# A change to a kernel

A Trainium2 kernel in Tile. Each change is traced through the code before it is run; then its result is given, and at the end why.

## The inputs

From the reference program:

~~~python
D_MODEL = 1024
BATCH = 1
SEQ = 128
DEPTH = 2
DEC_BATCH = 1
DEC_SEQ = 512
PAST_LEN = 128
GRID_W = 64
N_MIXERS = 2
N_ATTN_LAYERS = (DEPTH + 1) // 2
N_REC_LAYERS = DEPTH // 2
N_HEADS = 16
N_KV_HEADS = 4
HEAD_DIM = D_MODEL // N_HEADS
AXIS_DIM = HEAD_DIM // 2
ATTN_WIDTH = N_HEADS * HEAD_DIM
KV_WIDTH = N_KV_HEADS * HEAD_DIM
Q_BLOCK = 128
ROPE_THETA = 10000.0
REC_EXPAND = 128
N_REC_HEADS = D_MODEL // REC_EXPAND
REC_DK = REC_EXPAND
REC_DV = D_MODEL // N_REC_HEADS
REC_KEY_WIDTH = N_REC_HEADS * REC_DK
REC_VAL_WIDTH = N_REC_HEADS * REC_DV
CHUNK = 16
NORM_EPS = 1e-6
LN_EPS = 1e-5
DEEPNORM_ALPHA = (2.0 * DEPTH) ** 0.25
DEEPNORM_BETA = (8.0 * DEPTH) ** -0.25
kernel_name = "hybrid_gqa_hgrn2_diffusion_step"
_drawn_inputs = setup_inputs
def setup_inputs(seed: int = 0) -> dict:
    key = jax.random.key(seed)
    ks = jax.random.split(key, 20)
    f32 = jnp.float32
    attn_in_w = 2 * ATTN_WIDTH + 2 * KV_WIDTH
    rec_in_w = 3 * REC_KEY_WIDTH + 2 * REC_VAL_WIDTH
    return {
        'x_prompt': jax.random.normal(ks[0], (BATCH, SEQ, D_MODEL), f32),
        'x_sample': jax.random.normal(ks[1], (DEC_BATCH, DEC_SEQ, D_MODEL), f32),
        'cache_k': jax.random.normal(ks[2], (DEC_BATCH, N_ATTN_LAYERS, PAST_LEN, N_KV_HEADS, HEAD_DIM), f32),
        'cache_v': jax.random.normal(ks[3], (DEC_BATCH, N_ATTN_LAYERS, PAST_LEN, N_KV_HEADS, HEAD_DIM), f32),
        'state_rec': 0.5 * jax.random.normal(ks[4], (DEC_BATCH, N_REC_LAYERS, 2, N_REC_HEADS, REC_DK, REC_DV), f32),
        'c': jax.random.normal(ks[5], (DEC_BATCH, D_MODEL), f32),
        'c_ctx': jax.random.normal(ks[6], (D_MODEL,), f32),
        'ada_w': 0.3 * D_MODEL ** -0.5 * jax.random.normal(ks[7], (DEPTH, D_MODEL, 3 * D_MODEL), f32),
        'ada_b': 0.02 * jax.random.normal(ks[8], (DEPTH, 3 * D_MODEL), f32),
        'attn_w_in': D_MODEL ** -0.5 * jax.random.normal(ks[9], (N_ATTN_LAYERS, D_MODEL, attn_in_w), f32),
        'attn_q_gain': 1.0 + 0.05 * jax.random.normal(ks[10], (N_ATTN_LAYERS, HEAD_DIM), f32),
        'attn_k_gain': 1.0 + 0.05 * jax.random.normal(ks[11], (N_ATTN_LAYERS, HEAD_DIM), f32),
        'attn_w_out': DEEPNORM_BETA * ATTN_WIDTH ** -0.5 * jax.random.normal(ks[12], (N_ATTN_LAYERS, ATTN_WIDTH, D_MODEL), f32),
        'rec_w_in': D_MODEL ** -0.5 * jax.random.normal(ks[13], (N_REC_LAYERS, D_MODEL, rec_in_w), f32),
        'rec_lower_bounds': 0.1 * jax.random.normal(ks[14], (DEPTH, 2, REC_KEY_WIDTH), f32),
        'rec_norm_gain': 1.0 + 0.05 * jax.random.normal(ks[15], (N_REC_LAYERS, REC_DV), f32),
        'rec_w_out': DEEPNORM_BETA * REC_VAL_WIDTH ** -0.5 * jax.random.normal(ks[16], (N_REC_LAYERS, REC_VAL_WIDTH, D_MODEL), f32),
        'ln_gain': 1.0 + 0.05 * jax.random.normal(ks[17], (DEPTH, D_MODEL), f32),
        'ln_bias': 0.02 * jax.random.normal(ks[18], (DEPTH, D_MODEL), f32),
    }
def setup_inputs(seed=0):
    import zlib
    import numpy as np
    out = dict(_drawn_inputs(seed))
    spreads = {}
    factors = {'cache_k': 8.0,
     'cache_v': 8.0,
     'state_rec': 8.0,
     'attn_q_gain': 8.0,
     'attn_w_out': 5.79,
     'rec_norm_gain': 28.04}
    for name, (base, spread) in spreads.items():
        noise = np.random.default_rng([zlib.crc32(name.encode()), seed]).standard_normal(out[name].shape)
        drawn = base * np.exp(spread * noise) if base else spread * noise
        out[name] = jnp.asarray(drawn.astype(out[name].dtype))
    for name, factor in factors.items():
        out[name] = (out[name] * factor).astype(out[name].dtype)
    return out
~~~

## The kernel

This version passes the check below. Parts that the changes do not touch are left out, as marked.

~~~python
import math
from collections import deque
from contextlib import ExitStack, nullcontext
import numpy as np
import concourse.bass as bass
import concourse.tile as tile
from concourse import mybir
from concourse._compat import with_exitstack
F32 = mybir.dt.float32
F32R = mybir.dt.float32r
U8 = mybir.dt.uint8
AF = mybir.ActivationFunctionType
ALU = mybir.AluOpType
AX = mybir.AxisListType
P = 128
# ... lines 16 to 51 left out
class Side:
    def __init__(self, *items):
        self.items = list(items)
    def step(self):
        while self.items:
            ready = self.items[0][2:]
            if ready and not ready[0]():
                return False
            try:
                next(self.items[0][1])
                return True
            except StopIteration:
                self.items.pop(0)
        return False
    def until(self, name):
        while any(i[0] == name for i in self.items):
            assert self.step()
    def finish(self):
        while self.step():
            pass
def weave(main, side, ratio):
    acc = 0.0
    for _ in main:
        acc += ratio() if callable(ratio) else ratio
        while acc >= 1.0:
            acc -= 1.0
            side.step()
class Lane:
    def __init__(self):
        self.t, self.due, self.gens = 0.0, 0.0, deque()
    def add(self, gen):
        self.gens.append([gen, self.t])
    def step(self):
        gen, start = self.gens[0]
        gap = next(gen, None)
        if gap is None:
            self.gens.popleft()
            self.due = self.t
        elif start is None:
            self.due = max(self.due, self.t - SLIP) + gap
        else:
            self.due = max(self.t, start + gap)
            self.gens[0][1] = None
    def advance(self, dt):
        self.t += dt
        while self.gens and self.t >= self.due:
            self.step()
    def finish(self, left=0):
        while len(self.gens) > left:
            self.step()
def drain(gen):
    for _ in gen:
        pass
@with_exitstack
def hybrid_step(ctx: ExitStack, tc: tile.TileContext, a: dict, o: dict):
    nc = tc.nc
    PSUM = bass.MemoryType.PSUM
    def pool(name, bufs, **kw):
        return tc.tile_pool(name=name, bufs=bufs, **kw)
    const = ctx.enter_context(pool("const", 1))
    tiny = ctx.enter_context(pool("tiny", 4))
# ... lines 113 to 134 stand in the diff
    nc.scalar.dma_start(small, a["small"])
    sel = small[:, 16:18]
    adab = view(small, 18, [[3 * KT, 2], [KT, 3], [1, KT]])
    sil = const.tile([P, KT, 32], F32, name="sil")
    nc.vector.memset(sil, 0.0)
    warm = const.tile([P, 1], F32, name="warm")
    nc.scalar.activation(warm, sil[:, 0, 31:32], AF.Silu)
    nc.scalar.activation(sil[:, :, 0:2], view(small, 0, [[2, KT], [1, 2]]), AF.Silu)
    ident = const.tile([P, P], F32, name="ident")
    nc.vector.tensor_scalar(adab[:, :, 1, :], adab[:, :, 1, :], 1.0, None, ALU.add)
    identr = const.tile([P, P], F32R, name="identr")
    eps = const.tile([P, 1], F32, name="eps")
    nc.vector.memset(eps, NORM_EPS)
    mhalf = const.tile([P, NKV * TT], F32, name="mhalf")
    nc.vector.memset(mhalf, -0.5)
    gcol = [const.tile([P, 2 * KT], F32, name=f"gcol{i}") for i in range(2)]
    gated = [dram.tile([1, 2 * D], F32, name=f"gated{i}") for i in range(2)]
    shsc = [const.tile([P, 2, KT, 2], F32, name=f"shsc{i}") for i in range(2)]
    def rsqrt(out, in_, scale, eps):
        n = in_.shape[-1]
        t = tiny.tile([P, NKV * TT], F32, tag="rs", name="rs_t")
        nc.vector.tensor_scalar(t[:, :n], in_, scale, eps, ALU.mult, ALU.add)
        nc.gpsimd.tensor_tensor(out, t[:, :n], mhalf[:, :n], ALU.pow)
    ahead = deque()
    order = deque()
    def load(dst, src):
        ins = nc.sync.dma_start(dst, src)
        if len(order) >= len(rest) - 8:
            tc.keep_in_program_order(ins)
    def load_parts(dst, src, n):
        w = dst.shape[-1] // n
        for i in range(n):
            load(dst[:, i * w:(i + 1) * w], src[:, i * w:(i + 1) * w])
    def pump():
        while order:
# ... lines 170 to 182 left out
            ahead.append((src, raw))
# ... lines 184 to 197 left out
    def wtile(shape, dt, tag, name):
        ring = rings[turn[tag] % len(rings)]
        turn[tag] += 1
        return ring.tile(shape, dt, tag=tag, name=name)
    class Weights:
        def __init__(self, name, c, engs=None):
            self.h, self.l = [], []
            for i in range(2):
                hi = wtile([P, 1024], F32R, tag="whi", name="whi")
                lo = wtile([P, 1024], F32R, tag="wlo", name="wlo")
                split_piece(hi, lo, (name, c, i), engs and engs[i])
                self.h.append(hi[:].rearrange("p (k n) -> p k n", k=4))
                self.l.append(lo[:].rearrange("p (k n) -> p k n", k=4))
# ... lines 211 to 214 left out
    def take(src):
        pump()
        got, raw = ahead.popleft()
        assert got == src, (got, src)
        return raw
    rowp = ctx.enter_context(pool("rowp", 2))
    def ada_part(ps, i, raw, first=0, queued=False):
        for q in range(4):
            ins = nc.tensor.matmul(ps[32 * q:32 * q + 32, :CW], sil[:, 4 * i + q, :], raw[:, q * CW:(q + 1) * CW],
                                   start=(i == first), stop=(i != first))
            if queued and q == 0:
                tc.keep_in_program_order(ins)
        pump()
    def ada_mms(ps, layer, c, i):
        ada_part(ps, i, take((f"ada_w{layer}", c, i)))
    def ada_whole(ps, c):
        raw = take(("ada_w0", c))
        for i in range(2):
            ada_part(ps, i, raw[:, i * 1024:(i + 1) * 1024], 0, True)
    def ada_row(ps):
        row = rowp.tile([P, CW], F32, tag="row", name="row")
        nc.vector.tensor_copy(row, ps[:, :CW])
        return row
    def ada_out(layer, c, row):
        part, c4 = divmod(c, 4)
        lead = layer == 0 and part < 2
        ps = bank1("adaps2")
        for j in range(2):
            ins = nc.tensor.matmul(ps[:, 2 * j:2 * j + 2], row[:, j * P:(j + 1) * P], sel, start=True, stop=True)
            if lead and j == 0:
                tc.keep_in_program_order(ins)
        src = ps[:, :4].rearrange("p (a b) -> p a b", a=2)
        first = layer * 3 * KT + (c if lead else part * KT + 2 * c4)
        bias = view(small, 18 + first, [[KT if lead else 1, 2], [0, 2]])
        if lead:
            nc.vector.tensor_tensor(shsc[0][:, :, c, :], src, bias, ALU.add)
            return None
        if part < 2:
            nc.vector.tensor_tensor(shsc[layer][:, part, 2 * c4:2 * c4 + 2, :], src, bias, ALU.add)
            return None
        nc.vector.tensor_tensor(view(gcol[layer], 2 * c4, [[1, 2], [KT, 2]]), src, bias, ALU.add)
        return (lambda: gate_row(layer)) if c4 == 3 else None
# ... lines 257 to 264 left out
    def ada_gen(chunks):
        todo, last = None, None
        for l, c in chunks:
            ps = bank1("adaps")
            both = [take((f"ada_w{l}", c, i)) for i in range(2)]
            for i in (1, 0):
                ada_part(ps, i, both[i], 1)
            yield
            if last:
                last()
            last = todo and ada_out(*todo)
            yield
            todo = (l, c, ada_row(ps))
        if last:
            last()
        if todo:
            last = ada_out(*todo)
            yield
            if last:
                last()
                yield
# ... lines 286 to 307 left out
    PIECES = [(nh, i) for nh in range(2) for i in range(4)]
    OUT1 = [(nh, i) for i in range(4) for nh in range(2)]
    ADA = [(0, 8 + i) for i in range(4)] + [(1, i) for i in range(12)]
    ADA_AT = (0,) + ADA_CUT + (len(ADA),)
    ADA_B = [ADA[ADA_AT[n]:ADA_AT[n + 1]] for n in range(4)]
    def ada_pieces(part):
        return [p for l, c in part for p in pieces(f"ada_w{l}", c)]
    FIRST = set()
    for c in (0, 6, 7, 8, 9):
        order.extend(pieces("attn_w_in", c))
    for c in range(3):
        order.extend(pieces("attn_w_in", c + 1))
        order.extend(ada_pieces(ADA_B[c]))
    order.extend(("attn_w_out",) + p for p in PIECES[:2])
    order.extend(ada_pieces(ADA_B[3]))
    order.extend(("attn_w_out",) + p for p in PIECES[2:])
    order.extend(("rec_w_in", h, i) for h in range(RH) for i in range(5))
    order.extend(("rec_w_out", nh, i) for nh, i in OUT1)
    src = ("rec_w_out",) + OUT1[0]
    order.remove(src)
    order.insert(order.index(("rec_w_in", RH - 1, 3)), src)
    rest = list(order)
    gate = [None, None]
    left = ctx.enter_context(ExitStack())
    right = ctx.enter_context(ExitStack())
    def lpool(name, bufs):
        return left.enter_context(pool(name, bufs))
    def rpool(name, bufs):
        return right.enter_context(pool(name, bufs, side="right"))
    hp = lpool("hp", 1)
    hhi = hp.tile([P, KT, NT], F32R, tag="hhi", name="hhi")
    hlo = hp.tile([P, KT, NT], F32R, tag="hlo", name="hlo")
    gsp = lpool("gsp", 1)
    h32 = gsp.tile([P, KT, NT], F32, tag="gs", name="h32")
    gate[0] = gsp.tile([P, 2, D], F32, tag="gate", name="gate0")
    qtab = rpool("qtab", 1)
    cosq = qtab.tile([P, TS, HD], F32, name="cosq")
    sinq = qtab.tile([P, TS, HD], F32, name="sinq")
    gains = qtab.tile([P, 2, HD], F32, name="gains")
    qg, kg = gains[:, 0], gains[:, 1]
    r0 = ExitStack()
    raw0 = r0.enter_context(pool("raw0", 2, side="right"))
    pq = ExitStack()
    prep = pq.enter_context(pool("prep", 1))
# ... lines 352 to 358 stand in the diff
    def bank_any(name):
        if not pop:
            return bank1(name)[:]
        n = spin[0] % 6
        spin[0] += 1
        if n < 2:
            return bank2(name)[:, 0, :]
        return pop[0].tile([P, 512], F32, tag="po", name=name)[:] if n == 2 else bank1(name)[:]
    rtab = wa.enter_context(pool("rtab", 1))
    wpa = wa.enter_context(pool("wpa", 2))
    rings[:] = [wpb, wpa]
    cosk = rtab.tile([P, TS, HD], F32, name="cosk")
    sink = rtab.tile([P, TS, HD], F32, name="sink")
    with pool("xin", 1) as xin:
        idle = xin.tile([P, P], F32, name="idle")
        nc.gpsimd.memset(idle, 0.0)
        rope = xin.tile([P, 2, TS, HD], F32, name="rope")
        ck = prep.tile([P, CW], F32, tag="ck", name="ck")
        order.clear()
        lead = []
        for ft in range(KT):
            lead.append(("ada_w0", ft))
            if ft % 2 == 0 and ft:
                lead.append(("attn_kv", 0, ft // 2))
            lead.append(("load", h32[:, ft, :], a["xT"][:, ft, :]))
            if ft == 0:
                lead.append(("attn_kv", 0, 0))
            lead += {5: [("load", rope, a["rope"]), ("load", gains, a["gains"]), ("load", ident, a["ident"])],
                     6: [("load", ck, a["cache_k"])]}.get(ft, [])
        FIRST = {src for src in lead if src[0] != "load"}
        order.extend(lead + rest)
        def tables():
            nc.vector.tensor_copy(identr, ident)
            nc.vector.tensor_scalar(qg, qg, 1.0 / math.sqrt(HD), None, ALU.mult)
            for t, r, g in ((cosq, 0, qg), (sinq, 1, qg), (cosk, 0, kg), (sink, 1, kg)):
# ... lines 394 to 401 left out
        ps_idle = bank1("idle")
# ... lines 403 to 409 left out
        def kv_tiles():
            hi = wtile([P, 1024], F32R, tag="whi", name="kvhi")
            lo = wtile([P, 1024], F32R, tag="wlo", name="kvlo")
            wkv.append((hi, lo))
# ... lines 414 to 417 left out
        def lead_in_tile():
            pin = tc.keep_in_program_order
            hi, lo = kv_tiles()
            raw = take(("attn_kv", 0, 0))
# ... lines 422 to 458 left out
        for ft in range(KT):
            if ft == 1:
                kv_mms(0, range(3))
            ps = bank1("adaps")
# ... lines 463 to 465 left out
            row = ada_row(ps)
# ... lines 467 to 472 left out
            ada_out(0, ft, row)
# ... lines 474 to 487 left out
    r0.close()
# ... lines 489 to 510 left out
    def rms_apply(ps, n, rstd, off=0):
# ... lines 512 to 568 left out
            c0 = (tt0 + i) * P
            nc.scalar.copy(X[:, :, c0:c0 + P], pt[:].rearrange("p (a b) -> p a b", a=4))
        return back
    def tok_unit(w, tt0, n, name):
        ps = bank1(name)
        for i in range(n):
            yield from tok_gen(ps[:, i * CW:(i + 1) * CW], w, tt0 + i, hhi, hlo)
        return ps
    def q_gen(c, X):
        w = Weights("attn_w_in", c, (nc.vector, nc.vector))
        yield
        yield
        pend = None
        for tt0, n in UNITS:
            ps = yield from tok_unit(w, tt0, n, "qmm")
            rstd = rms_stat(ps, n)
            yield
            if pend:
                for i in range(pend[1]):
                    pend[0](i)
                    yield
            else:
                yield
            yield
            qn = rms_apply(ps, n, rstd)
            r = rope_apply(qn, tt0, n, cosq, sinq, qg)
            yield
            pend = (q_split(r, tt0, n, c % 2, X, bank1), n)
        yield
        yield
        yield
        for i in range(pend[1]):
            pend[0](i)
            yield
    xq = [rpool("xq0", 1)]
# ... lines 604 to 611 stand in the diff
        ws = {0: first_w}
        def settle():
            while backs:
                backs.popleft()()
        rk = rtab.tile([P, NKV * TT], F32, name="rk")
        def k_stats():
            ss = rtab.tile([P, NKV * TT], F32, name="ssk")
            for tt0, m in UNITS:
                t = kr[tt0] = rtab.tile([P, m * CW], F32, tag=f"kr{tt0}", name="kr")
                for i in range(m):
                    nc.scalar.activation(t[:, i * CW:(i + 1) * CW], acc[tt0 + i][:, :CW], AF.Square)
                nc.vector.tensor_reduce(ss[:, NKV * tt0:NKV * (tt0 + m)], t[:].rearrange("p (h d) -> p h d", d=HD), AX.X, ALU.add)
            rsqrt(rk, ss, 1.0 / HD, NORM_EPS)
        def k_norm():
            for tt0, m in UNITS:
                for i in range(m):
                    tt = tt0 + i
                    nc.vector.tensor_tensor(view(kr[tt0], i * CW, [[HD, NKV], [1, HD]]),
                                            acc[tt][:, :CW].rearrange("p (h d) -> p h d", d=HD),
                                            view(rk, NKV * tt, [[1, NKV], [0, HD]]), ALU.mult)
        def k_rope(n):
            tt0, m = UNITS[n]
            rope_apply(kr[tt0], tt0, m, cosk, sink, kg, kr[tt0])
            if tt0 == TS:
                nc.gpsimd.dma_start(o["new_k"], kr[tt0])
        def k_split(n):
            tt0, m = UNITS[n]
            backs.append(split_k(kr[tt0], m, P * (tt0 + 1)))
        def v_job(tt):
            (nc.scalar.copy, nc.vector.tensor_copy)[tt % 2](vv[:, tt + 1, :], acc[tt][:, CW:])
            if tt == TS:
                nc.gpsimd.dma_start(o["new_v"], vv[:, tt + 1, :])
        rq = rtab.tile([P, NKV * TT], F32, name="rq")
        def q_stats():
            ss = rtab.tile([P, NKV * TT], F32, name="ssq")
# ... lines 647 to 649 left out
        def q_job(n):
# ... lines 651 to 653 left out
            backs.append(lambda: [back(i) for i in range(m)])
        nc.gpsimd.dma_start(vv[:, 0, :], a["cache_v"])
        ws[6] = Weights("attn_w_in", 6, LEAD_LO)
        w = ws.pop(0)
        q0, kr = [], {}
        for n, (tt0, m) in enumerate(UNITS):
# ... lines 660 to 662 left out
            q0.append(ps)
# ... lines 664 to 673 left out
        later = [lambda n=n: q_job(n) for n in range(3)] + [lambda: backs.append(split_k(ck, 1, 0))]
        later += [lambda n=n: k_split(n) for n in range(3)]
        step = 0
        for ch in range(6, 10):
            if ch < 9:
                ws[ch + 1] = Weights("attn_w_in", ch + 1, LEAD_LO)
            w = ws.pop(ch)
            for mt in range(2):
                for j, (t0, t1) in enumerate(HALVES):
# ... lines 683 to 686 left out
                    if step % 2 or not later:
                        settle()
                    if step % 2 and later:
                        later.pop(0)()
# ... lines 691 to 699 left out
    later = []
    def defer(n, fn):
        if n == 0:
            fn()
        else:
            later.append([n, fn])
    def tick():
        due = [f for f in later if f[0] <= 1]
        later[:] = [f for f in later if f[0] > 1]
        for f in later:
            f[0] -= 1
        for _, fn in due:
            fn()
# ... lines 713 to 722 left out
    def prob_tile(name):
        ring = [p for p, n in probs for _ in range(n)]
        nprob[0] += 1
        p = ring[nprob[0] % len(ring)]
        return p.tile([P, NT], F32, tag="p", name=name, bufs=dict(probs)[p])
    def prompt_unit(c):
        st = {}
        def front():
            X = Xs[c]
            psc = bank2("pscp")
# ... lines 733 to 736 left out
            p = st["p"] = prob_tile("pp")
# ... lines 738 to 750 left out
        def trans():
            pt = bank1("ptp")
            for h in range(4):
                s = (h % 2 * 2 + h // 2) * P
                nc.tensor.transpose(pt[:, s:s + P], st["p"][:, h * P:(h + 1) * P], ident)
            st["s"] = keep_pt(pt, 512, nc.scalar.copy)
        def apply():
            pot = pop[0].tile([P, 512], F32, tag="po", name="potp")
            av_mms(pot, 5, c, [st["s"][:, j * CW:(j + 1) * CW] for j in range(2)], True, True)
            av_out(pot, gs[:, 2 * c:2 * c + 2, 512:])
        return c, [front], [trans, lambda: None], apply
    live = {}
    front_of = [0]
    back_of = [0]
    def sample_unit(c, h, qh):
        j = h % 2
        ps, pts = {}, {}
        def front(i):
            sc = bank2("sc")
# ... lines 770 to 781 left out
        def trans(k0, m):
            pt = bank1("pt")
# ... lines 784 to 790 left out
        def pair():
            mine = {k: live.pop(k) for k in list(live)}
            def apply():
                pot = pop[0].tile([P, 512], F32, tag="po", name="pot")
# ... lines 795 to 801 left out
    def att_gen(side):
        units = []
        for c in range(4):
            units.append(prompt_unit(c))
            units += [sample_unit(c, 2 * pr + j, qh) for pr in range(2) for qh in range(2) for j in range(2)]
        AHEAD = 2
        def fronts(u):
            if u >= len(units):
                return []
            c, fr = units[u][:2]
            front_of[0] = c
            side.until(f"q{c}")
            return list(fr)
        def run(f):
            f()
            tick()
        for u in range(AHEAD):
            for f in fronts(u):
                run(f)
                yield
        pending = []
        def flush():
            while pending:
                run(pending.pop(0))
                yield
        for u, (c, _, back, end) in enumerate(units):
            fr = fronts(u + AHEAD)
            for n, b in enumerate(back):
                run(b)
                yield
                if n == 1:
                    yield from flush()
                if n and fr:
                    run(fr.pop(0))
                    yield
            for f in fr:
                run(f)
                yield
# ... lines 840 to 848 stand in the diff
    wa.close()
    rings[:] = [wpb]
    sm = rpool("sm", 4)
    probs.append((sm, 4))
    xq.append(rpool("xq1", 1))
    lbr = const.tile([P, 2, 2, RH], F32, name="lbr")
    tc.keep_in_program_order(nc.scalar.dma_start(lbr, a["lb"]))
    lbt = const.tile([P, 2, RH], F32, name="lbt")
    omlb = const.tile([P, 2, RH], F32, name="omlb")
    mx = const.tile([P, 2, RH], F32, name="mx")
    nc.vector.tensor_tensor(mx, lbr[:, 0], lbr[:, 1], ALU.max)
    for i in range(2):
        nc.vector.tensor_tensor(lbr[:, i], lbr[:, i], mx, ALU.subtract)
    nc.scalar.activation(lbr, lbr, AF.Exp)
    nc.vector.tensor_tensor(mx, lbr[:, 0], lbr[:, 1], ALU.add)
    nc.vector.reciprocal(mx, mx)
    for i in range(2):
        nc.vector.tensor_tensor(lbr[:, i], lbr[:, i], mx, ALU.mult)
    nc.vector.tensor_tensor(lbt, lbr[:, 0], lbr[:, 1], ALU.add)
    nc.vector.tensor_tensor(lbt, lbt, lbr[:, 0], ALU.subtract)
    nc.vector.tensor_scalar(omlb, lbt, -1.0, 1.0, ALU.mult, ALU.add)
    wo = {}
    def wo_gen(layer, pieces, wpool):
        for nh, i in pieces:
            hi = wpool.tile([P, 1024], F32R, tag=f"wohi{nh}{i}", name="wohi")
            lo = wpool.tile([P, 1024], F32R, tag=f"wolo{nh}{i}", name="wolo")
            wo[nh, i] = tuple(t[:].rearrange("p (k n) -> p k n", k=2) for t in (hi, lo))
            split_piece(hi, lo, ("attn_w_out" if layer == 0 else "rec_w_out", nh, i), nc.vector)
            yield
    def split_act(dst_hi, dst_lo, src, eng=None):
        nc.scalar.copy(dst_hi, src)
        (eng or nc.vector).tensor_tensor(dst_lo, src, dst_hi.bitcast(F32), ALU.subtract)
    def split_gs(ks):
        for k in ks:
            split_act(hhi[:, k, :], hlo[:, k, :], gs[:, k, :])
            yield
    ws = ExitStack()
    woa, wr = [], []
    def prefetch_gen():
        wb.close()
        pq.close()
        wr.append(lpool("wr", 2))
        woa.append(ws.enter_context(pool("woa", 1)))
        yield from wo_gen(0, PIECES[:2], woa[0])
    def q_next(c):
        Xs[c] = xq[c % 2].tile([P, 4, NT], F32R, tag="X", name=f"X{c}")
        yield from q_gen(c, Xs[c])
    def mixed(q, ada):
        owed = 0.0
        for _ in q:
            yield
            owed += MIX
            while owed >= 1.0:
                owed -= 1.0
                if next(ada, True) is None:
                    yield
        yield from ada
    for c in range(1, 4):
        side.items.append((f"q{c}", mixed(q_next(c), ada_gen(ADA_B[c - 1])), lambda c=c: front_of[0] >= c - 1))
    side.items.append(("w", prefetch_gen()))
    def last_gen(ada):
        splits = split_gs(range(6))
        for n, _ in enumerate(ada):
            yield
            if n % 2:
                next(splits, None)
        yield from splits
# ... lines 916 to 927 stand in the diff
    lnp = cs.enter_context(pool("lnp", 1, side="right"))
    wob = cs.enter_context(pool("wob", 1, side="right"))
    def out_mms(ps, tt, nh, ghi, glo, ks=range(KT), cols=slice(0, 512), queued=False):
        t = slice(tt * P, (tt + 1) * P)
        for k in ks:
            hi, lo = (w[:, k % 2, cols] for w in wo[nh, k // 2])
            ins = nc.tensor.matmul(ps, ghi[:, k, t], hi, start=(k == 0), stop=False)
            if queued and k == ks[0]:
                tc.keep_in_program_order(ins)
            nc.tensor.matmul(ps, ghi[:, k, t], lo, start=False, stop=False)
            nc.tensor.matmul(ps, glo[:, k, t], hi, start=False, stop=(k == KT - 1))
    class Norm:
        def __init__(self, layer, tt, ps=None, parts=2):
            self.layer, self.tt, self.w = layer, tt, D // parts
            self.two_pass = layer == 1 and tt < TS
            if layer == 0:
                ps = bank2("outp")
            self.ps = ps and [ps[:, nh, :] for nh in range(2)]
            if layer == 0:
                self.x = lnp.tile([P, D], F32, tag="x", name="x", bufs=2)
                nc.gpsimd.dma_start(self.x, xd[tt])
            else:
                self.x = resid.pop(tt)
            self.y = lnp.tile([P, D], F32, tag="y", name="y", bufs=2)
            self.st = tiny.tile([P, parts, 6], F32, tag=f"st{parts}", name="st")
        def part(self, n, ps):
            s = slice(n * self.w, (n + 1) * self.w)
            y = self.y[:, s]
            g = gate[self.layer][:, 1 if self.tt == TS else 0, s]
            nc.vector.tensor_tensor(y, ps, g, ALU.mult)
            nc.vector.scalar_tensor_tensor(y, self.x[:, s], ALPHA, y, ALU.mult, ALU.add)
            if not self.two_pass:
                nc.vector.bn_stats(self.st[:, n, :], y)
        def finish(self):
# ... lines 962 to 967 left out
            nc.vector.bn_aggr(mv, self.st[:].rearrange("p a b -> p (a b)"))
            rsqrt(rstd, mv[:, 1:2], 1.0, LN_EPS)
            for nh in range(2):
                s = slice(nh * 512, (nh + 1) * 512)
                if self.layer == 0:
                    nc.vector.tensor_scalar(y[:, s], y[:, s], mv[:, 0:1], rstd, ALU.subtract, ALU.mult)
                else:
                    nc.vector.scalar_tensor_tensor(x[:, s], y[:, s], mv[:, 0:1], lng[:, s], ALU.subtract, ALU.mult)
                    nc.vector.scalar_tensor_tensor(x[:, s], x[:, s], rstd, lnb[:, s], ALU.mult, ALU.add)
                    (nc.sync, nc.scalar)[nh].dma_start(yd[self.tt][:, s], x[:, s])
# ... lines 978 to 1000 left out
    def h1_tile(tt, y):
        s = 1 if tt == TS else 0
        pt = bank2("h1t")
# ... lines 1004 to 1006 left out
        for nh in range(2):
            h = lnp.tile([P, 512], F32, tag="h", name="h1", bufs=2)
            for f in range(4):
                ft = 4 * nh + f
                src, dst = pt[:, nh, f * P:(f + 1) * P], h[:, f * P:(f + 1) * P]
# ... lines 1012 to 1016 left out
            f = slice(4 * nh, 4 * nh + 4)
# ... lines 1018 to 1021 left out
    def proj_gen(h, H, first):
        loc, wvg = {}, []
        def tiles():
            H["A"] = g2.tile([P, 4 * NT], F32, tag="A", name="A")
# ... lines 1026 to 1038 left out
        def load_q(i, spare=None):
            w = load(i + 2, spare)
            loc[i] = [bank2("rps")] + [t.rearrange("p (k n) -> p k n", k=KT) for t in w]
        def load_vg(spare):
            for i in range(2):
                wvg.append([t.rearrange("p (k n) -> p k n", k=4) for t in load(i, spare if i else None)])
        def vg_mms(tt):
            if tt % 4 == 0:
                loc["vg", tt // 4] = bank2("vgps")
# ... lines 1048 to 1090 left out
            nc.scalar.activation(halves(s2[:]), pv, AF.Sigmoid, scale=-1.0)
            nc.scalar.activation(A[:, ko:ko + NT], s2, AF.Copy, scale=om)
            with tc.high_priority() if h == RH - 1 and d else nullcontext():
                nc.vector.tensor_tensor(A[:, qo:qo + NT], q, T[:, fo:fo + NT], ALU.mult)
            if d == 1:
                kd = loc["kd"] = g1.tile([P, NT], F32, tag="s2", name="kd")
                nc.vector.tensor_tensor(kd, A[:, KF:KF + NT], A[:, KB:KB + NT], ALU.add)
        load_vg(None if first else gsp)
        if first:
            yield 0.0
        else:
            load_q(0)
        for tt in range(TS):
            yield from vg_mms(tt)
        if first:
            load_q(0, g2)
        yield from vg_mms(TS)
        lane.finish(1)
        tiles()
        evac_vg()
        for i in range(3):
            if i:
                load_q(i)
            yield from mms(i, 0)
            yield from mms(i, 1)
            evac(i)
        H["q"], H["kd"] = loc["q"], loc["kd"]
        yield 0.0
    lane = Lane()
    H = {}
    first = proj_gen(0, H, True)
    next(first)
    norms = {}
    for tt, nh in ((0, 0), (1, 0), (0, 1), (1, 1), (2, 0), (2, 1), (3, 0), (3, 1), (4, 0), (4, 1)):
        if nh == 0:
            norms[tt] = Norm(0, tt)
        out_mms(norms[tt].ps[nh], tt, nh, hhi, hlo)
        with tc.high_priority() if tt < 2 else nullcontext():
            norms[tt].part(nh, norms[tt].ps[nh])
        if nh == 1:
            with tc.high_priority() if tt == TS else nullcontext():
                norms[tt].finish()
            if tt > 1:
                h1_tile(tt - 1, norms[tt - 1].y)
            elif tt == 1:
                h1_tile(0, norms[0].y)
    for n in range(8):
        if n == 4:
            h1_tile(TS, norms[TS].y)
        next(first)
    cs.close()
    ws.close()
    ghi = hp.tile([P, KT, NT], F32R, tag="hhi", name="ghi")
    glo = hp.tile([P, KT, NT], F32R, tag="hlo", name="glo")
    cs = ExitStack()
    g2 = cs.enter_context(pool("g2", 2, side="right"))
    gx = ExitStack()
    g1 = gx.enter_context(pool("g1", 1, side="right"))
    ngain = h1p.tile([P, 1], F32, name="ngain")
    nc.scalar.dma_start(ngain, a["norm_gain"])
    masks = h1p.tile([P, 5, 32], U8, name="masks")
    mst = g1.tile([P, 5, 32], F32, tag="kt", name="mst")
    nc.scalar.dma_start(mst, a["masks"])
    nc.vector.tensor_copy(masks, mst)
    held = []
    def gla_gen(h, H, last=False):
        A, T, v, g = H["A"], H["T"], H["v"], H["g"]
        S = g1.tile([P, 2, TS, P], F32, tag="S", name="S")
        nc.scalar.dma_start(S[:, 0, 0, :], a["state"][0, h])
        nc.scalar.dma_start(S[:, 1, TS - 1, :], a["state"][1, h])
        Tb = g1.tile([P, NT], F32, tag="Tb", name="Tb")
        cur, nxt = T, Tb
        def kcopy(w, tag):
            nb = NT // (2 * w)
# ... lines 1165 to 1208 left out
        for lev in (0, 2, 4):
# ... lines 1210 to 1218 left out
            pair = bank2("lv")
# ... lines 1220 to 1223 left out
            else:
                wider = pair if last else bank2("lw")
# ... lines 1226 to 1259 left out
        kp = bank2("kp")
# ... lines 1261 to 1266 left out
        sp = bank2("sp")
# ... lines 1268 to 1282 left out
        op = bank2("op")
# ... lines 1284 to 1290 left out
        on = g1.tile([P, NT], F32, tag="on", name="on")
# ... lines 1292 to 1303 left out
        pt = bank2("oT")
# ... lines 1305 to 1312 left out
        if h == RH - 2:
            held.append(low)
# ... lines 1315 to 1317 left out
    class Residual:
        def __init__(self):
            self.todo = deque((n, tt) for n in range(4) for tt in range(TT))
            self.live = []
            self.gb = None
        def load(self, n, tt):
# ... lines 1324 to 1329 left out
            t = g1.tile([P, CW], F32, tag="rx", name="rx", bufs=2)
            pin(nc.gpsimd.dma_start(t, x1d[tt][:, c]))
            self.live.append((t, x1a[tt][:, c]))
        def step(self):
            pin = tc.keep_in_program_order
            for t, dst in self.live:
                pin(nc.gpsimd.tensor_tensor(t, t, self.gb[0], ALU.mult))
                pin(nc.gpsimd.tensor_tensor(t, t, self.gb[1], ALU.add))
                pin(nc.gpsimd.dma_start(dst, t))
            self.live = []
            for _ in range(2):
                if self.todo and not (self.live and self.todo[0][1] == 0):
                    self.load(*self.todo.popleft())
    residual = Residual()
    outs = {}
    wh = lpool("wh", 1)
    whole = []
    def wo_tiles(n):
        if n == 0:
            w = gsp.tile([P, 2, 1024], F32R, tag="gate", name="w1")
            return [w[:, 0, :], w[:, 1, :]]
        if n == 1:
            return [wr.tile([P, 1024], F32R, tag=t, name=t)[:] for t in ("whi", "wlo")]
        if n == 2:
            return [wh.tile([P, 1024], F32R, name=f"wh{i}")[:] for i in range(2)]
        if n == 3:
            return [wh.tile([P, 1024], F32R, name="wh2")[:], g2.tile([P, 1024], F32R, tag="T", name="wh3")[:]]
        if n == 4:
            for pl, t, nm in ((gsp, "gs", "w2"), (h1p, "h1lo", "w3")):
                w = pl.tile([P, 5, 1024], F32R, tag=t, name=nm)
                whole.extend([w[:, i, :], w[:, i + 1, :]] for i in (0, 2))
        return whole[n - 4]
    def wo_split(n):
        hi, lo = wo_tiles(n)
        split_piece(hi, lo, ("rec_w_out",) + OUT1[n], nc.vector, n > 3)
        wo[OUT1[n]] = tuple(t.rearrange("p (k n) -> p k n", k=2) for t in (hi, lo))
    def out_part(tt, ks):
        if tt not in outs:
            outs[tt] = bank2("outp")
        for k in ks:
            for nh in range(2):
                out_mms(outs[tt][:, nh, :], tt, nh, ghi, glo, [k], queued=(k, nh) == (ks[0], 0))
    for h in range(RH):
        H = {} if h else H
        for n, dt in enumerate(proj_gen(h, H, False) if h else first):
            lane.advance(dt)
            if h == RH - 1 and n in (12, 19, 20, 21):
                wo_split((12, 19, 20, 21).index(n))
        if h == RH - 1:
            out_part(0, (0, 1))
            out_part(1, (0,))
        lane.add(gla_gen(h, H, h == RH - 1))
    while residual.todo or residual.live:
        residual.step()
    while len(lane.gens) > 2:
        lane.step()
    assert len(lane.gens) == 2
    def tail_gen():
        yield
        out_part(1, (1,))
        lane.finish(1)
        out_part(0, (2,))
        yield
        out_part(0, (3,))
        out_part(1, (2, 3))
        gate[1] = g2.tile([P, 2, D], F32, tag="A", name="gate1")
        gate_load(1)
        yield
        held.pop()()
        yield
        out_part(2, (0, 1))
        yield
        wo_split(4)
        yield
        out_part(2, (2, 3))
        wo_split(5)
        yield
# ... lines 1407 to 1409 left out
        out_part(1, (4,))
        yield
        wo_split(7)
        out_part(0, (5,))
        out_part(1, (5,))
        yield
        out_part(2, (4, 5))
        out_part(0, (6,))
        out_part(1, (6,))
        yield
        out_part(2, (6,))
        yield
    resid = {}
    def load_resid(tt):
        resid[tt] = rawp.tile([P, D], F32, tag="raw", name="x1")
        tc.keep_in_program_order(nc.gpsimd.dma_start(resid[tt], x1a[tt]))
    for tt in range(3):
        load_resid(tt)
    side = Side(("t", tail_gen()))
    weave(lane.gens[-1][0], side, SIDE_T)
    side.finish()
    gx.close()
    ls = ExitStack()
    lnp = ls.enter_context(pool("lnp1", 1, side="right"))
    ln1 = g2.tile([P, 2, D], F32, tag="A", name="ln1")
    lng, lnb = ln1[:, 0, :], ln1[:, 1, :]
    for t, nm in ((lng, "ln_g"), (lnb, "ln_b")):
        nc.scalar.dma_start(t, a[nm][1:2, :].to_broadcast((P, D)))
    for tt in range(TT):
        parts = 4 if tt == TS else 2
        norm = Norm(1, tt, outs.get(tt), parts)
        if tt in outs:
            for nh in range(2):
                out_mms(norm.ps[nh], tt, nh, ghi, glo, [KT - 1])
            for nh in range(2):
                norm.part(nh, norm.ps[nh])
        else:
            w = D // parts
            for n in range(parts):
                nh, c = divmod(n * w, 512)
                ps = bank2("outp")[:, 0, :w]
                out_mms(ps, tt, nh, ghi, glo, cols=slice(c, c + w))
                norm.part(n, ps)
        norm.finish()
        if tt + 3 < TT:
            load_resid(tt + 3)
    ls.close()
# ... lines 1457 to 1463 stand in the diff
    rows = np.repeat(np.arange(n // GRID_W, dtype=np.float32), GRID_W)
    cols = np.tile(np.arange(GRID_W, dtype=np.float32), n // GRID_W)
    ax = HD // 2
    inv = (1.0 / (np.float32(ROPE_THETA) ** (np.arange(0, ax, 2, dtype=np.float32) / np.float32(ax)))).astype(np.float32)
    ar, ac = rows[:, None] * inv[None, :], cols[:, None] * inv[None, :]
    cos = np.cos(np.concatenate([ar, ar, ac, ac], axis=-1))
    sin = np.sin(np.concatenate([ar, -ar, ac, -ac], axis=-1))
    rope = np.stack([cos, sin]).astype(np.float32).reshape(2, TS, P, HD).transpose(2, 0, 1, 3)
    sel = np.zeros((P, 2), np.float32)
    for q in range(4):
        sel[32 * q + np.arange(2), np.arange(2)] = 1.0
    i, j = np.arange(P)[:, None] % 32, np.arange(32)[None, :]
    masks = [i == j] + [(i // (2 * h) == j // (2 * h)) & (i // h != j // h) for h in (2, 4, 8, 16)]
    masks = np.stack(masks, axis=1).astype(np.float32)
    return {"ident": np.eye(P, dtype=np.float32), "rope": rope, "sel": sel, "masks": masks}
def _chunks(w, c=CW):
    k, n = w.shape
    return w.reshape(k // P, P, n // c, c).transpose(2, 1, 0, 3).reshape(n // c, P, -1)
def _layout(inputs):
    g = {k: np.asarray(v) for k, v in inputs.items()}
    r = _constants()
    r["xs"], r["xp"] = g["x_sample"][0], g["x_prompt"][0]
    x = np.concatenate([r["xs"], r["xp"]])
    r["xT"] = x.reshape(NT, KT, P).transpose(2, 1, 0)
    cond = np.stack([g["c"][0], g["c_ctx"]]).reshape(2, KT, P).transpose(2, 1, 0)
    w0 = g["ada_w"][0]
    w0 = np.concatenate([w0[:, :2 * D].reshape(D, 2, KT, P).transpose(0, 2, 1, 3).reshape(D, 2 * D), w0[:, 2 * D:]], axis=1)
    r["ada_w0"], r["ada_w1"] = _chunks(w0), _chunks(g["ada_w"][1])
    adab = g["ada_b"].reshape(2, 3, KT, P).transpose(3, 0, 1, 2)
    r["small"] = np.concatenate([cond.reshape(P, -1), r.pop("sel"), adab.reshape(P, -1)], axis=1)
    r["attn_w_in"], r["attn_w_out"] = _chunks(g["attn_w_in"][0]), _chunks(g["attn_w_out"][0], 512)
    r["rec_w_out"] = _chunks(g["rec_w_out"][0], 512)
    w = _chunks(g["rec_w_in"][0], P).reshape(5, RH, P, KT, P)
    vg = np.stack([w[3], w[4]], axis=3).reshape(RH, P, 2 * D)
# ... lines 1498 to 1506 left out
    return {k: np.ascontiguousarray(v) for k, v in r.items()}
def kernel(**inputs):
    import concourse.bacc as _bacc
    from concourse.bass_utils import run_bass_kernel_spmd as _run
    nc = _bacc.Bacc("TRN2", target_bir_lowering=False, num_devices=1, dynamic_dma_scratch_size=4096)
    arrays, a, o = {}, {}, {}
    for name, v in _layout(inputs).items():
        arrays[f"in_{name}"] = v
        a[name] = nc.dram_tensor(f"in_{name}", v.shape, mybir.dt.from_np(v.dtype), kind="ExternalInput").ap()
    for name, shape in _OUTS.items():
# ... lines 1517 to 1524 left out
~~~

## The check

Each version is built for the chip and then run in the instruction-level simulator with its race detector on. The run must end, and the outputs must be finite and agree with the reference within bounds. A version can fail by a data race, a semaphore race, a deadlock, NaN or inf, wrong values, a read of memory that it has not written, or a refusal by the build. The simulator fills memory that was never written with NaN and refuses most reads of bytes that still belong to an earlier tile. Tile gives a tile its slot at its first write; tiles of one tag take their slots in the order in which the code first writes them, while other ready work may be reordered; a deadlock over slots is found when the kernel is built.

## Change 1, to the kernel above

~~~diff
--- before.py
+++ after.py
@@ -113,22 +113,18 @@
     rawp = ctx.enter_context(pool("rawp", 6))
     dram = ctx.enter_context(pool("dram", 1, space=bass.MemoryType.DRAM))
     pools = {}
+    turns = [0]
     def bank2(name):
-        return pools["b2"].tile([P, 2, 512], F32, tag="b2", name=name)
+        ring = [pools[k] for k in ("b2", "b2b") if k in pools]
+        turns[0] += 1
+        return ring[turns[0] % len(ring)].tile([P, 2, 512], F32, tag="b2", name=name)
     def bank1(name):
         if "b1" not in pools:
             return bank2(name)[:, 0, :]
         return pools["b1"].tile([P, 512], F32, tag="b1", name=name)
-    class Phase:
-        def __init__(self, n2, n1):
-            self.st = ExitStack()
-            if n2:
-                pools["b2"] = self.st.enter_context(pool("b2", n2, space=PSUM))
-            pools.pop("b1", None)
-            if n1:
-                pools["b1"] = self.st.enter_context(pool("b1", n1, space=PSUM))
-        def close(self):
-            self.st.close()
+    banks = ctx.enter_context(ExitStack())
+    ph = banks.enter_context(ExitStack())
+    pools["b1"] = ph.enter_context(pool("b1", 3, space=PSUM))
     blk = tc.block(name="lead", schedule_with_timeline_sim=True)
     blk.__enter__()
     small = const.tile([P, 66], F32, name="small")
@@ -352,7 +348,6 @@
     wb = ExitStack()
     wpb = wb.enter_context(pool("wpb", 2))
     wa = ExitStack()
-    ph = Phase(0, 3)
     pst = ExitStack()
     pacc = pst.enter_context(pool("pacc", 1, space=PSUM))
     spin = [0]
@@ -604,8 +599,8 @@
     Xs = {0: xq[0].tile([P, 4, NT], F32R, tag="X", name="X0")}
     def open_rest():
         pst.close()
-        pools["b2"] = ph.st.enter_context(pool("b2", 2, space=PSUM))
-        pop.append(ph.st.enter_context(pool("pop", 1, space=PSUM)))
+        pools["b2"] = banks.enter_context(pool("b2", 2, space=PSUM, side="right"))
+        pop.append(ph.enter_context(pool("pop", 1, space=PSUM)))
     pop = []
     def lead_in(att):
         backs = deque()
@@ -840,9 +835,8 @@
             back_of[0] = c
             if end:
                 pending.append(end if len(back) == 2 else end())
-        yield from flush()
-        while later:
-            tick()
+        ending.extend(pending)
+    ending = []
     side = Side()
     att = att_gen(side)
     lead_in(att)
@@ -916,12 +910,18 @@
     side.items.append(("a", last_gen(ada_gen(ADA_B[3])), lambda: back_of[0] == 3))
     weave(att, side, lambda: SIDE_B[len(side.items) < 2])
     side.finish()
+    blk.__exit__(None, None, None)
+    for f in ending:
+        f()
+    while later:
+        tick()
     ph.close()
+    pools.pop("b1")
     right.close()
     wr = wr[0]
     rings[:] = [wr]
-    blk.__exit__(None, None, None)
-    ph = Phase(4, 0)
+    pools["b2b"] = banks.enter_context(pool("b2b", 2, space=PSUM))
+    turns[0] = 1
     h1p = rpool("h1p", 1)
     h1lo = h1p.tile([P, KT, NT], F32R, tag="h1lo", name="h1lo")
     cs = ExitStack()
@@ -1457,7 +1457,7 @@
     cs.close()
     right.close()
     left.close()
-    ph.close()
+    banks.close()
 _OUTS = {"yp": (128, 1024), "ys": (512, 1024), "new_k": (128, 256), "new_v": (128, 256), "new_s": (2, RH, P, P)}
 def _constants():
     n = TS * P
~~~

### Trace

**Step 1. The diff, hunk by hunk.**
- Hunk 1: `bank2` picks from a ring of `pools["b2"]` and `pools["b2b"]` by a counter `turns`. `Phase` goes; `banks` and `ph` are ExitStacks; `b1` (3 PSUM banks) opens before the block.
- Hunk 2: `ph = Phase(0, 3)` goes.
- Hunk 3: `b2` (2 slots of 2 banks) opens on the right side and lives in `banks`; `pop` (1 bank) lives in `ph`.
- Hunk 4: the last `pending` functions go to `ending`; the final flush and ticks leave `att_gen`.
- Hunk 5: the block exits first, then `ending` and the ticks run, then `ph.close()`. `b1` leaves `pools`, `b2b` (2 slots of 2 banks) opens, and `turns[0] = 1`. Before, one pool of 4 slots opened here.
- Hunk 6: `banks.close()` at the end.

**Step 2. PSUM space.** Is any bank claimed twice? A slot `[P, 2, 512]` F32 is 4 KiB, two of the eight 2 KiB banks. The Trainium skill's PSUM page gives 8 banks of 2 KiB per partition. In the lead, `b1` has 3 and `pacc` at most 5, as before. After `pst.close()`: 3 + 4 + 1 = 8. After `ph.close()` frees `b1` and `pop`: 4 + 4 = 8. The left side is opened b1, pacc and closed pacc, then pop, then pop and b1 closed together in reverse order; `b2` is alone on the right. Space fits.

**Step 3. Names.** `ending` is assigned before `att` is first iterated, so `ending.extend(pending)` finds it. `pools.pop("b1")` finds its key. At `banks.close()` the inner `ph` is already empty. `pop[0]` is used by the `apply` in `ending` before `ph.close()`, so its pool is open.

**Step 4. Deferred attention ends.** Does any reader of `gs` come before its writer now? `yield from flush()` runs when `n == 1` of each later unit, so what remains is the last unit's end, for c = 3, which writes `gs[:, 7, 256:512]`. The side work splits `split_gs(range(6))`, that is k = 0 to 5 only. The splits of k = 6, 7 are not printed. The first `out_mms` comes after `ending` and after `while later: tick()`. The deferred functions all still run. The side generators end in `side.finish()` without needing these ends. This closes on the printed lines.

**Step 5. The ring in the second half: first trips.** With `turns[0] = 1`, call 1 makes it 2, `2 % 2 = 0`, so `b2`; call 2 goes to `b2b`; and so on. `Norm(0, 0)` outp: b2. `Norm(0, 1)`: b2b. `h1_tile(0)`: b2. `Norm(0, 2)`: b2b. Each is read out by its own norm or h1 copies, so the slot of call n is freed by call n-2 of the same pool. No tile here outlives its neighbours by a later dependency.

**Step 6. A middle trip.** A projection calls `vgps` twice and `rps` three times; the GLA generator calls `lv`, sometimes `lw`, then `kp`, `sp`, `op`, `oT`. Could two projection tiles in one pool stop a GLA tile of the previous head? They would be released by `evac_vg()` and `evac(i)`, which read the projection of head h. The printed lines give them no need of head h-1's PSUM tile, so a wait there ends; it costs time only. The evacuation bodies are left out.

**Step 7. The long-lived tiles.** `out_part` stores `outs[tt] = bank2("outp")` and keeps it. At h = 7:
`out_part(0, (0, 1))`
`out_part(1, (0,))`
These are two consecutive calls, so `outs[0]` and `outs[1]` land in different pools, say X and Y. Each pool then has one free slot. Their last accumulation is `out_mms(norm.ps[nh], tt, nh, ghi, glo, [KT - 1])`, after the weave, with k = 7. That needs `ghi[:, 7]`, the result of the last head. They cannot be released before head 7 finishes.

**Step 8. The third one.** `tail_gen` runs `out_part(2, (0, 1))` in its fifth step, while `weave(lane.gens[-1][0], side, SIDE_T)` advances head 7's GLA. `outs[2]` is also held until its k = 7 matmul. It takes the last slot of one pool, say X. Now X holds two tiles that both wait for head 7, and Y holds one and has one free slot. In the old pool of 4, three were held and one slot was left, which every later tile could take in turn. In the ring the next call goes to Y, and the one after it goes to X, whatever is free in Y.

**Step 9. Does head 7 make two calls after that?** Its GLA calls are `lv` three times (`wider = pair if last`), then `kp`, `sp`, `op`, `oT`: seven. After the loop `assert len(lane.gens) == 2` holds and nothing has stepped head 7 before the weave, so all seven fall in the weave. The tail has about a dozen steps, ordered to fill the whole of that GLA; its fifth is before the middle. `SIDE_T` and the yields in the GLA are left out, so the exact point is not certain. If the fifth step falls before `op` is called, at least `op` and `oT` follow, one of them in X. Only if it came after `op` would `oT` alone follow, in Y, and pass.

**Step 10. Can the blocked tile be rescued?** A tile in X for `op` or `oT` gets a slot when `outs[0]` (or `outs[1]`) or `outs[2]` is released. Each needs its k = 7 matmul, which reads `ghi[:, 7]`, which is derived from that blocked tile. The cycle closes: the last head's tile waits for outs, outs wait for the last head. Reordering does not help, since tiles of one tag take their slots in the order in which the code first writes them, and `outs[2]` is written before the blocked tile. The start value of `turns` only swaps X and Y.

**Step 11. Remaining places.** In the final norms, `tt = 0, 1, 2` use `outs`, and later `bank2("outp")` tiles follow once these are read; no fault. The moved block exit puts `ph.close()` and `right.close()` outside the block, but the pools' last readers come earlier in the code.

**Step 12. Weighing.** Space, names and the deferred ends hold. The split of one pool of four into two alternating pools of two loses the shared last slot, while three accumulators stay open until head 7 ends. The forecast is a slot deadlock found while building; the remaining doubt is the left-out pace of the weave.

Verdict before the run: it deadlocks (chance of passing: 36 in 100).

### Result

The version deadlocked.

~~~text
DeadlockException: Deadlock detected!
Tile ln1_9795 (needed by I-9796, InstDMACopy from kernel.py::1437) is waiting for a slot of tag 'A' of pool 'g2' (bufs=2); all of that tag's slots are held by A_8943, gate1_9483.
Tile kp_9673 (needed by I-9674, InstMatmult from kernel.py::1263) is waiting for a slot of tag 'b2' of pool 'b2' (bufs=2); all of that tag's slots are held by outp_9371, outp_9541.
If the tiles on a line above must be live at the same time, raise bufs= for their tag or give some of them another tag.
  line 1519, in kernel: with tile.TileContext(nc) as tc:
~~~

## Trying a fix

Steps 7 to 10 found this fault. `outp_9541` is likely `outs[2]`, and `outp_9371` is `outs[0]` or `outs[1]`; together they fill `b2`, and `kp_9673` is the head-7 call sent there. The `ln1_9795` line, where `A_8943` and `gate1_9483` hold tag `A`, follows from it.

~~~diff
--- before.py
+++ after.py
@@ -1343,4 +1343,5 @@
     residual = Residual()
     outs = {}
+    parked = {}
     wh = lpool("wh", 1)
     whole = []
@@ -1367,4 +1368,7 @@
         if tt not in outs:
             outs[tt] = bank2("outp")
+            if tt == 2:
+                key = ("b2", "b2b")[turns[0] % 2]
+                parked[key] = pools.pop(key)
         for k in ks:
             for nh in range(2):
@@ -1429,4 +1433,5 @@
     weave(lane.gens[-1][0], side, SIDE_T)
     side.finish()
+    pools.update(parked)
     gx.close()
     ls = ExitStack()
~~~

After `outs[2]` its pool leaves the ring, so every remaining head-7 tile goes to the other pool, which has one accumulator and one free slot. That is the single shared slot the old pool of four left. PSUM use stays at eight banks, and the ring is restored before the norms. The risk is a left-out consumer needing two such tiles at once, but the passing version had no second slot there either. Chance of passing: 88 in 100.

The patched version passed the check.

The run confirms that the build no longer deadlocks and the check passes; the patched version was not run on a chip. The patch cures the fault and leaves the rest of the change in place. It gives up the alternation between the pools from `outs[2]` until `side.finish()`. The reopening by `pools.update(parked)` was not tested alone, so the run does not prove that it is needed.

## Why change 1 failed

A tile that a counter has assigned to a pool can take only that pool's slots, so a pool filled by accumulators that wait for the last head must not be given a tile of that head. The rule comes from the message and the code. Before the change the four slots were one pool: three accumulators left one slot that every later tile could take in turn.

On a chip. The build stops while the instructions are being ordered, so no program exists and nothing reaches a chip.

The trace in hindsight. Steps 7 to 10 decided it, and they hold. The counts hold on recount: seven calls of `bank2` in the last head, the third accumulator in the tail's fifth step, three held tiles out of four slots.

Step 9 named `op` and `oT` as the least that must follow; the message shows the cycle already at `kp`, which settles the doubt about the weave's pace. Steps 9 and 10 rested on left-out lines: `SIDE_T`, the yields of `gla_gen`, and the lines that write `ghi`. Step 5 is wrong in one detail: each pool has two slots and the calls alternate, so in these first trips, where no tile stays open, call n reuses a slot of call n-4 or an earlier call of its pool, not one freed by call n-2. Step 4 says that it closes on the printed lines, and that is false: it also rested on left-out lines, those of the sample units' ends and the splits of k = 6 and 7. The patched version bears out its claim that those ends may run later, after the block exit.

To carry over. When one pool is split into pools chosen by a counter, place each tile that stays open across other work and count the free slots in each pool separately; a free slot in the other pool does not help a tile already assigned.
